# Rebalancing of the attention phase: differential-head statistics moved to GpSimd, with new issue-order edges, priorities and fill counts

A Trainium2 kernel in Tile, reviewed for correctness before it was run.

## The reference

~~~python
import math
import jax, jax.numpy as jnp
from jax import lax
import numpy as np
D_MODEL = 1024
BATCH = 1
SEQ = 512
DEPTH = 1
HEAD_DIM = 64
SWA_HEADS = 8
SWA_KV_HEADS = 2
SWA_GROUP = SWA_HEADS // SWA_KV_HEADS
WINDOW = 128
DIFF_HEADS = 4
DIFF_VDIM = 2 * HEAD_DIM
BLOCK = 128
D_FF = 2816
CONV_WIDTH = 3
RMS_EPS = 1e-6
NEG_INF = -1e30
SWA_Q = SWA_HEADS * HEAD_DIM
SWA_KV = SWA_KV_HEADS * HEAD_DIM
DIFF_QK = DIFF_HEADS * 2 * HEAD_DIM
DIFF_V = DIFF_HEADS * DIFF_VDIM
IN_COLS = SWA_Q + 2 * SWA_KV + 2 * DIFF_QK + DIFF_V + 2 * D_MODEL
kernel_name = "hybrid_swa_sink_diffattn_alibi_convffn_adaln"
def _rmsnorm(x, g):
    xf = x.astype(jnp.float32)
    y = xf * lax.rsqrt(jnp.mean(xf * xf, axis=-1, keepdims=True) + RMS_EPS)
    return (y * g.astype(jnp.float32)).astype(x.dtype)
def _alibi_slopes(n):
    return jnp.array([2.0 ** (-8.0 * (i + 1) / n) for i in range(n)], dtype=jnp.float32)
def _sliding_window_attention(q, k, v, sinks, slopes):
    b, s, _, d = q.shape
    nb = s // BLOCK
    qb = q.reshape(b, nb, BLOCK, SWA_KV_HEADS, SWA_GROUP, d)
    def with_prev(t):
        tb = t.reshape(b, nb, BLOCK, SWA_KV_HEADS, d)
        prev = jnp.concatenate([jnp.zeros_like(tb[:, :1]), tb[:, :-1]], axis=1)
        return jnp.concatenate([prev, tb], axis=2)
    kb, vb = with_prev(k), with_prev(v)
    scores = jnp.einsum('bnqkgd,bnskd->bnkgqs', qb, kb).astype(jnp.float32) * (d ** -0.5)
    qi = jnp.arange(BLOCK)[:, None]
    kj = jnp.arange(2 * BLOCK)[None, :]
    delta = qi + BLOCK - kj
    key_pos = jnp.arange(nb)[:, None, None] * BLOCK - BLOCK + kj[None]
    valid = (delta >= 0) & (delta < WINDOW) & (key_pos >= 0)
    bias = -slopes[:, :, None, None] * delta.astype(jnp.float32)
    scores = jnp.where(valid[None, :, None, None], scores + bias, NEG_INF)
    sink = jnp.broadcast_to(sinks.astype(jnp.float32).reshape(SWA_KV_HEADS, SWA_GROUP, 1, 1),
                            scores.shape[:-1] + (1,))
    probs = jax.nn.softmax(jnp.concatenate([scores, sink], axis=-1), axis=-1)[..., :-1]
    out = jnp.einsum('bnkgqs,bnskd->bnqkgd', probs.astype(v.dtype), vb)
    return out.reshape(b, s, SWA_HEADS * d)
def _diff_attention(q, k, v, lam, lam_init, subln_g, slopes):
    b, s = q.shape[:2]
    nb = s // BLOCK
    qb = jnp.moveaxis(q.reshape(b, nb, BLOCK, DIFF_HEADS, 2, HEAD_DIM), 1, 0)
    key_pos = jnp.arange(s)
    scale = HEAD_DIM ** -0.5
    def block_fn(args):
        qblk, n = args
        scores = jnp.einsum('bqhmd,bshmd->bhmqs', qblk, k).astype(jnp.float32) * scale
        q_pos = n * BLOCK + jnp.arange(BLOCK)
        delta = q_pos[:, None] - key_pos[None, :]
        scores = scores - slopes[:, None, None, None] * delta.astype(jnp.float32)
        scores = jnp.where(delta >= 0, scores, NEG_INF)
        p = jax.nn.softmax(scores, axis=-1)
        a = p[:, :, 0] - lam * p[:, :, 1]
        return jnp.einsum('bhqs,bshe->bqhe', a.astype(v.dtype), v)
    out = lax.map(block_fn, (qb, jnp.arange(nb)))
    out = jnp.moveaxis(out, 0, 1).reshape(b, s, DIFF_HEADS, DIFF_VDIM)
    out = _rmsnorm(out, subln_g) * (1.0 - lam_init)
    return out.reshape(b, s, DIFF_V)
def _conv_ffn(h, w_up, conv_w, conv_b, w_down):
    u = h @ w_up
    a, g = jnp.split(u, 2, axis=-1)
    s = a.shape[1]
    ap = jnp.pad(a, ((0, 0), (CONV_WIDTH - 1, 0), (0, 0)))
    a = ap[:, 0:s] * conv_w[0] + ap[:, 1:s + 1] * conv_w[1] + ap[:, 2:s + 2] * conv_w[2] + conv_b
    return (jax.nn.gelu(a, approximate=False) * g) @ w_down
def setup_inputs(seed: int = 0) -> dict:
    key = jax.random.key(seed)
    ks = jax.random.split(key, 20)
    nrm = lambda k, shape, s: jax.random.normal(k, shape, jnp.float32) * s
    D = D_MODEL
    return {
        "x": nrm(ks[0], (BATCH, SEQ, D), 1.0),
        "c": nrm(ks[1], (BATCH, D), 1.0),
        "w_ada": nrm(ks[2], (DEPTH, D, 6 * D), 0.5 * D ** -0.5),
        "b_ada": nrm(ks[3], (DEPTH, 6 * D), 0.02),
        "norm1_g": 1.0 + nrm(ks[4], (DEPTH, D), 0.02),
        "w_in": nrm(ks[5], (DEPTH, D, IN_COLS), D ** -0.5),
        "swa_sinks": nrm(ks[6], (DEPTH, SWA_HEADS), 1.0),
        "diff_lambda": nrm(ks[7], (DEPTH, 4, HEAD_DIM), 0.1),
        "diff_subln_g": 1.0 + nrm(ks[8], (DEPTH, DIFF_VDIM), 0.02),
        "w_branch_swa": nrm(ks[9], (DEPTH, SWA_Q, D), SWA_Q ** -0.5),
        "w_branch_diff": nrm(ks[10], (DEPTH, DIFF_V, D), DIFF_V ** -0.5),
        "w_out": nrm(ks[11], (DEPTH, D, D), D ** -0.5),
        "norm2_g": 1.0 + nrm(ks[12], (DEPTH, D), 0.02),
        "w_up": nrm(ks[13], (DEPTH, D, 2 * D_FF), D ** -0.5),
        "conv_w": nrm(ks[14], (DEPTH, CONV_WIDTH, D_FF), CONV_WIDTH ** -0.5),
        "conv_b": nrm(ks[15], (DEPTH, D_FF), 0.02),
        "w_down": nrm(ks[16], (DEPTH, D_FF, D), D_FF ** -0.5),
        "final_g": 1.0 + nrm(ks[17], (D,), 0.02),
    }
def reference(x, c, w_ada, b_ada, norm1_g, w_in, swa_sinks, diff_lambda, diff_subln_g,
              w_branch_swa, w_branch_diff, w_out, norm2_g, w_up, conv_w, conv_b, w_down, final_g):
    b, s, _ = x.shape
    sizes = [SWA_Q, SWA_KV, SWA_KV, DIFF_QK, DIFF_QK, DIFF_V, D_MODEL, D_MODEL]
    points = [int(p) for p in np.cumsum(sizes)[:-1]]
    slopes_swa = _alibi_slopes(SWA_HEADS).reshape(SWA_KV_HEADS, SWA_GROUP)
    slopes_diff = _alibi_slopes(DIFF_HEADS)
    cs = jax.nn.silu(c)
    for l in range(DEPTH):
        mod = cs @ w_ada[l] + b_ada[l]
        shift1, scale1, gate1, shift2, scale2, gate2 = [m[:, None, :] for m in jnp.split(mod, 6, axis=-1)]
        h = _rmsnorm(x, norm1_g[l]) * (1.0 + scale1) + shift1
        proj = h @ w_in[l]
        qa, ka, va, qd, kd, vd, ga, gd = jnp.split(proj, points, axis=-1)
        out_a = _sliding_window_attention(
            qa.reshape(b, s, SWA_HEADS, HEAD_DIM),
            ka.reshape(b, s, SWA_KV_HEADS, HEAD_DIM),
            va.reshape(b, s, SWA_KV_HEADS, HEAD_DIM),
            swa_sinks[l], slopes_swa)
        lam_init = 0.8 - 0.6 * math.exp(-0.3 * l)
        lp = diff_lambda[l].astype(jnp.float32)
        lam = jnp.exp(jnp.sum(lp[0] * lp[1])) - jnp.exp(jnp.sum(lp[2] * lp[3])) + lam_init
        out_d = _diff_attention(
            qd.reshape(b, s, DIFF_HEADS, 2, HEAD_DIM),
            kd.reshape(b, s, DIFF_HEADS, 2, HEAD_DIM),
            vd.reshape(b, s, DIFF_HEADS, DIFF_VDIM),
            lam, lam_init, diff_subln_g[l], slopes_diff)
        merged = (jax.nn.sigmoid(ga) * (out_a @ w_branch_swa[l])
                  + jax.nn.sigmoid(gd) * (out_d @ w_branch_diff[l]))
        x = x + gate1 * (merged @ w_out[l])
        h2 = _rmsnorm(x, norm2_g[l]) * (1.0 + scale2) + shift2
        x = x + gate2 * _conv_ffn(h2, w_up[l], conv_w[l], conv_b[l], w_down[l])
    return _rmsnorm(x, final_g)
_drawn_inputs = setup_inputs
def setup_inputs(seed=0):
    import zlib
    import numpy as np
    out = dict(_drawn_inputs(seed))
    spreads = {}
    factors = {'norm1_g': 8.0,
     'swa_sinks': 100.505,
     'diff_lambda': 3.973,
     'diff_subln_g': 27.309,
     'norm2_g': 8.0,
     'conv_b': 22.233,
     'final_g': 24.826}
    for name, (base, spread) in spreads.items():
        noise = np.random.default_rng([zlib.crc32(name.encode()), seed]).standard_normal(out[name].shape)
        drawn = base * np.exp(spread * noise) if base else spread * noise
        out[name] = __import__('jax').numpy.asarray(drawn.astype(out[name].dtype))
    for name, factor in factors.items():
        out[name] = (out[name] * factor).astype(out[name].dtype)
    return out
~~~

## The kernel before

This version passed the check below.

Parts that the change does not touch are left out, as marked.

~~~python
from contextlib import ExitStack
import concourse.bass as bass
import concourse.tile as tile
from concourse import mybir
from concourse.masks import make_identity
from concourse._compat import with_exitstack
F32 = mybir.dt.float32
F32R = mybir.dt.float32r
AF = mybir.ActivationFunctionType
ALU = mybir.AluOpType
PSUM = bass.MemoryType.PSUM
P = 128
D = 1024
S = 512
KT = D // P
NT = S // P
DFF = 2816
FT = DFF // P
EPS = 1e-6
NEG = -1e30
LAM_INIT = 0.2
SWA_PAIRS = 4
DIFF_HEADS = 4
WB = 3
HP = 100000
ST = 6
ADA_LATE = 180
ADA_EVERY = 5
G1_AT = 12
M5_AT = 4
STAT_LAG = (6, 6, 6, 6)
ROW_LAG = (8, 8, 8, 5)
NORM_LAG = (30, 30, 30, 24)
VA_AT = 5
SWA_FILL = (2, 1, 6, 2, 2, 2, 2, 5, 0)
DIFF_FILL = (3, 2, 4, 2)
NCOL = 161
G1COL = NCOL + 16
G2COL = NCOL + 24
TILE_QA, TILE_QD, TILE_KD, TILE_GA, TILE_GD = -2, 2, 6, 10, 18
@with_exitstack
def kernel_body(
    ctx: ExitStack,
    tc: tile.TileContext,
    x: bass.AP,
# ... lines 46 to 60 left out
):
# ... lines 62 to 64 left out
    def pool(name, bufs=1, space=None, stack=ctx):
        kw = {} if space is None else {"space": space}
        return stack.enter_context(tc.tile_pool(name=name, bufs=bufs, reuse_waits="tile", **kw))
    cpool = pool("const")
# ... lines 69 to 72 left out
    def bank(tag, bufs, shape, name, dt=F32):
        return ps.tile(shape, dt, tag=tag, bufs=bufs, name=name)
# ... lines 75 to 79 left out
        return bank("t", 2, list(shape), name)
    def vbank(name, shape=(P, S)):
        return bank("v", 1, list(shape), name)
    def raw_tile(shape, name):
        return wp.tile(shape, F32, tag="raw", bufs=4, name=name)
    def to_rows(dst, lo, n, name):
        turned = vbank(name, (P, P))
        nc.tensor.transpose(turned, cols[:, lo + n - P : lo + n], ident)
        part = cpool.tile([32, P], F32, tag="part", name=name + "p")
        with tc.high_priority(offset=HP):
            nc.scalar.copy(part, turned[96:])
        d = dp.tile([n, P], F32, name=name + "d")
        nc.gpsimd.dma_start(d, part[32 - n :])
        nc.gpsimd.dma_start(dst, d.rearrange("k q -> (k q)").partition_broadcast(P))
    casts, lows, recent = [None], [None], [None, None]
    def split_pair(raw, shape, name):
        hi = wp.tile(shape, F32R, tag="whi", bufs=WB, name=name + "_h")
        lo = wp.tile(shape, F32R, tag="wlo", bufs=WB, name=name + "_l")
        casts[0], lows[0] = split(hi, lo, raw)
        recent[:] = recent[1:] + lows
        return hi, lo
    def split(hi, lo, src):
        return nc.scalar.copy(hi, src), nc.vector.tensor_sub(lo, src, hi.bitcast(F32))
    def mm3(o, lh, ll, rh, rl, start, stop):
        nc.tensor.matmul(o, lh, rh, start=start, stop=False)
        nc.tensor.matmul(o, lh, rl, start=False, stop=False)
        nc.tensor.matmul(o, ll, rh, start=False, stop=stop)
    ident = cpool.tile([P, P], F32, name="ident")
    make_identity(nc, ident)
    ones = cpool.tile([P, P], F32, name="ones")
    nc.gpsimd.memset(ones, 1.0)
    warm = cpool.tile([P, 1], F32, name="warm")
    nc.vector.memset(warm, 0.0)
    nc.scalar.activation(warm, warm, AF.Exp)
    hold = cpool.tile([P, 1], F32, name="hold")
    mhalf = cpool.tile([P, 4], F32, name="mhalf")
    nc.gpsimd.memset(mhalf, -0.5)
    cols = cpool.tile([P, NCOL + 32], F32, name="cols")
    nc.scalar.dma_start(cols[:, :NCOL], columns)
# ... lines 119 to 121 left out
    sink = cpool.tile([P, 8], F32, name="sink")
    lamv = cpool.tile([P, 4, 64], F32, name="lamv")
    def rstd_start(ssq, n, d, wpool, plus=None):
        ms = wpool.tile([P, n], F32, tag="rs_a", bufs=3, name="ms")
        if plus is None:
            nc.vector.tensor_scalar(ms, ssq, 1.0 / d, EPS, ALU.mult, ALU.add)
        else:
            nc.vector.scalar_tensor_tensor(ms, ssq, 1.0 / d, plus, ALU.mult, ALU.add)
        r0 = wpool.tile([P, n], F32, tag="rs_c", bufs=3, name="r0")
        nc.gpsimd.tensor_tensor(r0, ms, mhalf[:, :n], ALU.pow)
        return ms, r0
    def rstd_end(dst, ms, r0, n, wpool):
        t = wpool.tile([P, n], F32, tag="rs_b", bufs=3, name="rt")
        if n == 1:
            nc.vector.scalar_tensor_tensor(t, r0, r0, ms, ALU.mult, ALU.mult)
        else:
            nc.vector.tensor_mul(t, r0, r0)
            nc.vector.tensor_mul(t, t, ms)
        nc.vector.scalar_tensor_tensor(dst, t, -3.0, r0, ALU.add, ALU.mult)
    def root_start(ssq, d, wpool, plus):
        r0 = wpool.tile([P, 1], F32, tag="rs_c", bufs=3, name="r0")
        nc.scalar.activation(r0, ssq, AF.Sqrt, bias=plus, scale=1.0 / d)
        ms = wpool.tile([P, 1], F32, tag="rs_a", bufs=3, name="ms")
        nc.vector.scalar_tensor_tensor(ms, ssq, 1.0 / d, plus, ALU.mult, ALU.add)
        return ms, r0
    def root_end(dst, ms, r0, wpool):
        nc.vector.reciprocal(r0, r0)
        rstd_end(dst, ms, r0, 1, wpool)
    def root_table(behind):
        nc.scalar.activation(warm, behind, AF.Sqrt, scale=0.0)
    def rstd_m2(dst, ssq, n, d, wpool, plus=None):
        rstd_end(dst, *rstd_start(ssq, n, d, wpool, plus), n, wpool)
    def parts_of(n):
        a = big.tile([P, 6, S], F32R, tag=f"h{n}A", name=f"hT{n}A")
        b = big.tile([P, 2, S], F32R, tag=f"h{n}B", name=f"hT{n}B")
        return [a[:, k] for k in range(6)] + [b[:, k] for k in range(2)]
    hTh, hTl = parts_of("h"), parts_of("l")
    p1 = ExitStack()
    pp = pool("p1", stack=p1)
    xT = big.tile([P, KT // 2, 2 * S], F32, tag="qa", name="xT")
    adaw, w0, wts = {}, {}, {}
    def load_ada(k):
        if k % 4 < 2:
            adaw[k] = big.tile([P, 2, D], F32, tag=("outh", "outl")[k % 4], name=f"adaw{k}")
        else:
            adaw[k] = pp.tile([P, 2, D], F32, tag="adaw", bufs=2, name=f"adaw{k}")
# ... lines 168 to 187 left out
    FEATURES = {0: 0, 5: 1, 1: 2, 2: 3}
    TOKENS = {3: 0, 4: 1, 6: 2, 7: 3}
    man = ExitStack()
    man.enter_context(tc.manual_schedule(engines={nc.vector.engine, nc.scalar.engine, nc.tensor.engine, nc.gpsimd.engine}))
    def keep_warm(n):
        for i in range(n):
            nc.tensor.matmul(acc[5][:, :P], ones, ones, start=True, stop=True)
    qsc = cpool.tile([P, 4], F32, name="qsc")
    for i in range(4):
        nc.gpsimd.memset(qsc[0:64, i : i + 1], 2.0 ** (i - 2))
        nc.gpsimd.memset(qsc[64:128, i : i + 1], 2.0 ** (i + 2))
    dsw = cpool.tile([P, 256], F32, name="dsw")
# ... lines 200 to 202 left out
    ddf = cpool.tile([P, 512], F32, name="ddf")
    nc.gpsimd.iota(ddf, [[1, 512]], base=-384, channel_multiplier=-1, allow_small_or_imprecise_dtypes=True)
    nc.gpsimd.affine_select(ddf, ddf, [[-1, 512]], ALU.is_ge, NEG, base=384, channel_multiplier=1)
    eps = cpool.tile([P, 1], F32, name="eps")
    nc.gpsimd.memset(eps, EPS)
    keep_warm(10)
    cs = cpool.tile([P, 8], F32, name="cs")
# ... lines 210 to 213 left out
    csb = big.tile([P, D], F32, tag="row", name="csb")
# ... lines 215 to 222 left out
    cb = cpool.tile([P, 8], F32, name="cb")
    nc.vector.tensor_mul(cb, bsc1, n1g)
    mods = {k: pp.tile([P, 16], F32, tag="mod", bufs=3, name=f"mod{k}") for k in range(KT)}
# ... lines 226 to 232 left out
    def split_hi(k, sl=slice(0, D)):
        pl, nb = (wp, WB) if k % 2 == 0 else (pp, 2)
        if k not in wts:
            wts[k] = [pl.tile([P, D], F32R, tag=g, bufs=nb, name=f"{g}0{k}") for g in ("whi", "wlo")]
# ... lines 237 to 239 left out
    NB = P
    ALL = slice(0, S)
# ... lines 242 to 254 left out
    sqs = [pp.tile([P, 2 * S], F32, tag="sq", bufs=4, name=f"sq{p}") for p in range(KT // 2)]
    HALVES = (slice(0, S // 2), slice(S // 2, S))
# ... lines 257 to 273 left out
    r0 = pp.tile([P, NT], F32, tag="rs_c", bufs=3, name="r0")
    nc.scalar.activation(r0, stat[:, :, 0], AF.Sqrt, bias=eps, scale=1.0 / D)
    ms = pp.tile([P, NT], F32, tag="rs_a", bufs=3, name="ms")
    nc.vector.tensor_scalar(ms, stat[:, :, 0], 1.0 / D, EPS, ALU.mult, ALU.add)
    nc.vector.reciprocal(r0, r0)
    rst = pp.tile([P, NT], F32, name="rst")
# ... lines 280 to 287 left out
    rstb = pp.tile([P, S], F32, name="rstb")
# ... lines 289 to 291 left out
    def h_tile(k, which, sl=ALL):
        if k not in hfs:
            hfs[k] = pp.tile([P, S], F32, tag="hf", bufs=2, name=f"hf{k}")
# ... lines 295 to 349 left out
    va = big.tile([P, NT, P], F32, tag="kvB", name="va")
# ... lines 351 to 354 left out
    qa = big.tile([P, 4, 2, S], F32R, tag="qa", name="qa")
    ka = big.tile([P, 2, 2, S], F32R, tag="kvA", name="ka")
    lower, upper = slice(0, 64), slice(64, P)
    outa = [big.tile([P, 4, S], F32R, tag=f"out{g}", name=f"outa{g}") for g in "hl"]
    def evac(hi, lo, src, scale=None):
        if scale is None:
            nc.scalar.copy(hi, src)
# ... lines 362 to 365 left out
    halves = ((lower, upper), (upper, lower))
    def stack(dst, src, scale, soon=HP, high=True, low=True):
        with tc.high_priority(offset=soon) if soon else ExitStack():
            sc = [scale if isinstance(scale, float) else scale[own] for own, _ in halves]
# ... lines 370 to 377 left out
    def double(dst, src, soon):
        with tc.high_priority(offset=soon):
            for j, (own, _) in enumerate(halves):
                nc.scalar.copy(dst[own, j, 0], src[own])
            for j, (own, _) in enumerate(halves):
                nc.vector.tensor_sub(dst[own, j, 1], src[own], dst[own, j, 0].bitcast(F32))
            for j, (own, other) in enumerate(halves):
                (nc.scalar.copy if j or soon == HP else nc.vector.tensor_copy)(dst[other, j], dst[own, j])
    vv = [big.tile([P, DIFF_HEADS, S], F32R, tag=f"vv{g}", name=f"vv{g}") for g in "hl"]
    vaT = big.tile([P, S], F32, tag="sq2", name="vaT")
    def keep_v(i, parts=(0, 1)):
# ... lines 389 to 391 left out
        if 0 in parts:
            nc.scalar.copy(hi, src)
        if 1 in parts:
            nc.vector.tensor_sub(lo, src, hi.bitcast(F32))
    def load_tile(n, name):
        r = raw_tile([P, KT, P], name)
        nc.sync.dma_start(r, w_tiles[n])
        return split_pair(r, [P, KT, P], name)
    man = ExitStack()
    man.enter_context(tc.manual_schedule(engines={nc.vector.engine, nc.scalar.engine}))
    first_tiles = [load_tile(TILE_QA + i, f"wqa{i}") for i in (2, 3)]
    nc.scalar.copy(ka[lower, 0, 0], acc[0][lower])
    nc.scalar.copy(ka[upper, 1, 0], acc[0][upper])
    nc.vector.tensor_sub(ka[lower, 0, 1], acc[0][lower], ka[lower, 0, 0].bitcast(F32))
    nc.vector.tensor_sub(ka[upper, 1, 1], acc[0][upper], ka[upper, 1, 0].bitcast(F32))
# ... lines 407 to 410 left out
    )
    nc.scalar.copy(ka[upper, 0, 0], acc[0][lower])
    nc.scalar.copy(ka[upper, 0, 1], ka[lower, 0, 1])
    nc.scalar.activation(qa[upper, 0, 1], acc[1][upper], AF.Copy, scale=qsc[upper, 0:1])
    nc.vector.tensor_copy(ka[lower, 1, 0], acc[0][upper])
# ... lines 416 to 420 left out
    keep_v(6, (0,))
    vat_copy = nc.scalar.copy(vaT, acc[5])
    man.close()
    keep_v(4, (0,))
    keep_v(7, (0,))
    def turn_va():
        pv = tbank("pva")
        for t in range(NT):
            nc.tensor.transpose(pv[:, t * P : (t + 1) * P], vaT[:, t * P : (t + 1) * P], ident)
        with tc.high_priority(offset=2 * HP):
            nc.scalar.copy(va.rearrange("p t d -> p (t d)"), pv)
    with tc.issue_after(tiles[KT - 1, 0].ins):
        nsink = cpool.tile([P, 8], F32, name="nsink")
        nc.vector.tensor_scalar_mul(nsink, sink, -1.0)
    man = ExitStack()
    man.enter_context(tc.manual_schedule(engines={nc.tensor.engine}))
    units, loaded, later = [], [], []
    current, tick, behind_dve = [], [0], []
    def prefetch(most=2):
        while units and len(loaded) < most:
            load, run = units.pop(0)
            loaded.append((load(), run))
    def fill(n):
        for _ in range(n):
            if not current:
                prefetch(2 if tick[0] else 1)
                if loaded:
                    wts, run = loaded.pop(0)
                    current.append(run(wts))
                    if tick[0]:
                        prefetch()
# ... lines 452 to 464 left out
            if tick[0] >= ADA_LATE and tick[0] % ADA_EVERY == 0:
                next(ada, None)
    def after(n, fn):
        later.append([n, fn])
    def steps(o, wts, rhs, nk, k0=0, cl=slice(0, P)):
        wh, wl = wts
# ... lines 471 to 476 left out
        pass
    def swa_scores(i, n0):
        if n0 == 0:
            c = pairs[i] = Pair()
            c.nm, c.lsum, c.es = (
                ap.tile([P, 2, NT], F32, tag=t, bufs=2, name=f"{t}{i}") for t in ("nm", "lsum", "es")
            )
            c.sb = [ap.tile([P, 2, P], F32, tag="st0", bufs=2, name=f"st{i}_0")]
            c.sb += [ap.tile([P, 2, 256], F32, tag="st", bufs=ST, name=f"st{i}_{n}") for n in range(1, NT)]
            c.pT = []
        c = pairs[i]
        sps = {j: sbank(f"sw{i}_{n0}_{j}", (P, 2, 256)) for j in range(2)}
        order = [(j, n) for j in range(2) for n in (n0, n0 + 1)]
        for j, n in order if i == 0 or n0 else order[::2] + order[1::2]:
            w = P if n == 0 else 2 * P
            k0 = max(0, n - 1) * P
            qs, ks = slice(n * P, (n + 1) * P), slice(k0, k0 + w)
            for b in range(2):
                nc.tensor.matmul(sps[j][:, n - n0, :w], qa[:, i, j, qs], ka[:, j, b, ks], start=b == 0, stop=b == 1)
        for j in range(2):
            for n in (n0, n0 + 1):
                w = P if n == 0 else 2 * P
                with tc.high_priority(offset=HP):
                    h = i + 4 * j
                    c.last = nc.vector.tensor_tensor_reduce(
                        c.sb[n][:, j, :w], sps[j][:, n - n0, :w], dsw[:, 256 - w : 256], -(2.0 ** -(h + 1)),
                        nsink[:, h : h + 1], ALU.add, ALU.min, c.nm[:, j, n : n + 1],
                    )
    def swa_softmax(i):
        with tc.high_priority(offset=HP):
            c = pairs[i]
            for j in range(2):
                h = i + 4 * j
                nc.scalar.activation(c.es[:, j], c.nm[:, j], AF.Exp, bias=sink[:, h : h + 1])
                for n in range(NT):
                    w = P if n == 0 else 2 * P
                    nc.scalar.activation(
                        c.sb[n][:, j, :w], c.sb[n][:, j, :w], AF.Exp, bias=c.nm[:, j, n : n + 1], scale=-1.0,
                        accum_out=c.lsum[:, j, n : n + 1],
                    )
                nc.vector.tensor_add(c.lsum[:, j], c.lsum[:, j], c.es[:, j])
# ... lines 518 to 521 left out
    def swa_transpose(i, j):
        c = pairs[i]
        pt = ap.tile([P, 1024], F32, tag=("aTh", "aTl")[j], bufs=2, name=f"pT{i}_{j}")
        for b in range(2):
            wb = 512 if b == 0 else 384
            tp = tbank(f"tp{i}_{j}_{b}")
            for m in range(wb // P):
                kb, n = 2 * b + m // 2, 2 * b + m // 2 + m % 2
                off = (kb - max(0, n - 1)) * P
                nc.tensor.transpose(tp[:, m * P : (m + 1) * P], c.sb[n][:, j, off : off + P], ident)
            with tc.high_priority(offset=2 * HP):
                c.copy = nc.scalar.copy(pt[:, b * 512 : b * 512 + wb], tp[:, :wb])
        c.pT.append(pt)
    def swa_values(i):
        o = (vbank, sbank)[i % 2](f"oa{i}")
        for kb in (0, 2, 1, 3):
            w = P if kb == 3 else 2 * P
            for j in range(2):
                hd = slice(64 * j, 64 * j + 64)
                nc.tensor.matmul(
                    o[hd, kb * P : kb * P + w], va[:, kb, hd], pairs[i].pT[j][:, kb * 256 : kb * 256 + w],
                    start=kb == 0, stop=kb == 3, skip_group_check=True,
                )
        evac(outa[0][:, i], outa[1][:, i], o)
    heads = {}
    def add_q(i):
        def q(wts):
            o = fbank(f"pqa{i}")
            yield from steps(o, wts, hT, KT)
            stack(qa[:, i], o, qsc[:, i : i + 1])
        units.append((None, q))
    def add_head(h):
        def q(wts):
            t = heads[h] = ap.tile([P, 6, S], F32R, tag="qk", bufs=2, name=f"qk{h}")
            o = fbank(f"pq{h}")
            yield from steps(o, wts, hT, KT)
            stack(t[:, 0:2], o, 2.0 ** (2 * h - 1), HP if h > 1 else HP // 2)
        def k(wts):
            t = heads[h]
            o = fbank(f"pk{h}")
            yield from steps(o, wts, hT, KT)
            double(t[:, 2:6].rearrange("p (j b) s -> p j b s", b=2), o, HP if h > 1 else HP // 2)
        for run, n in ((q, TILE_QD), (k, TILE_KD)):
            units.append((lambda n=n: load_tile(n + h, f"w{n}_{h}"), run))
    AW = 384
    def diff_scores(*ss):
        ops = []
        for s in ss:
# ... lines 570 to 575 left out
            for m in range(2):
                for b in range(2):
                    nc.tensor.matmul(
                        sps[m], t[:, m, n * P : (n + 1) * P], t[:, 2 + 2 * m + b, :w], start=b == 0, stop=b == 1
                    )
            ops.append((s, sps, w))
        for s, sps, w in ops:
            h, n = divmod(s, NT)
            mx = ap.tile([P, 2], F32, tag="dmx", bufs=3, name=f"dmx{h}_{n}")
            pm = []
            for m in range(2):
                st = ap.tile([P, w], F32, tag="st", bufs=ST, name=f"sd{h}_{n}_{m}")
                with tc.high_priority(offset=HP):
                    nc.vector.tensor_tensor_reduce(
                        st, sps[m], ddf[:, 512 - w : 512], -(2.0 ** (-2 * (h + 1))), 3e38, ALU.add, ALU.min,
                        mx[:, m : m + 1],
                    )
                pm.append(st)
            scored[s] = mx, pm
    def diff_softmax(s):
        with tc.high_priority(offset=HP):
            h, n = divmod(s, NT)
            mx, pm = scored[s]
            if n == 0:
                sums[h] = ap.tile([P, 2, NT], F32, tag="dls", bufs=2, name=f"dls{h}")
            l0, l1 = (sums[h][:, m, n : n + 1] for m in range(2))
            for m in range(2):
                nc.scalar.activation(
                    pm[m], pm[m], AF.Exp, bias=mx[:, m : m + 1], scale=-1.0, accum_out=(l0, l1)[m]
                )
            nc.vector.reciprocal(l1, l1)
            nc.vector.scalar_tensor_tensor(l1, l0, nlam, l1, ALU.mult, ALU.mult)
            end = nc.vector.scalar_tensor_tensor(pm[0], pm[1], l1, pm[0], ALU.mult, ALU.add)
            probs[s] = pm[0]
        return end
    def diff_transpose(s):
        h, n = divmod(s, NT)
        if n == 0:
            aTs[h] = [ap.tile([P, 1664], F32R, tag=g, bufs=2, name=f"{g}{h}") for g in ("aTh", "aTl")]
        tp = tbank(f"td{h}_{n}")
        for k in range(n + 1):
            nc.tensor.transpose(tp[:, k * P : (k + 1) * P], probs[s][:, k * P : (k + 1) * P], ident)
        hi, lo = (a.rearrange("p (b q) -> p b q", q=P)[:, n : 4 * n + 1 : 3] for a in aTs[h])
        with tc.high_priority(offset=HP):
            evac(hi, lo, tp[:, : (n + 1) * P].rearrange("p (k q) -> p k q", q=P))
    def diff_values(h):
        aTh, aTl = aTs[h]
# ... lines 623 to 630 left out
        sq = big.tile([P, S], F32, tag="sq2", name=f"sq{h}")
        of = big.tile([P, S], F32, tag=("kvA", "kvB")[h % 2], name=f"of{h}")
        nc.scalar.activation(sq, o, AF.Square)
        nc.scalar.activation(of, o, AF.Copy, scale=sublnc)
        def stats():
            pss = vbank(f"pss{h}", (P, NT))
            for n in range(NT):
                nc.tensor.matmul(pss[:, n : n + 1], sq[:, n * P : (n + 1) * P], ones[:, 0:1], start=True, stop=True)
            rs = cols[:, NCOL + NT * h : NCOL + NT * h + NT]
            l0, e0 = sums[h][:, 0], sums[h][:, 1]
            nc.vector.scalar_tensor_tensor(e0, l0, EPS, l0, ALU.mult, ALU.mult)
            with tc.high_priority(offset=HP):
                rstd_m2(rs, pss, NT, P, ap, plus=e0)
            last = h == DIFF_HEADS - 1
            rb = big.tile([P, S], F32, tag="sq2", name="rb3") if last else ap.tile([P, S], F32, tag="rb", name=f"rb{h}")
            def spread():
                with ExitStack() as place:
                    for b in recent:
                        place.enter_context(tc.issue_after(b.ins))
                    nc.vector.tensor_mul(of, of, rb)
                with tc.high_priority(offset=HP):
                    split(vv[0][:, h], vv[1][:, h], of)
            after(ROW_LAG[h], lambda: to_rows(rb, NCOL + NT * h, NT, f"rs{h}"))
            after(NORM_LAG[h], spread)
        after(STAT_LAG[h], stats)
    def ada_behind(op):
# ... lines 657 to 659 left out
    late_mod = cpool.tile([P, 32], F32, name="late_mod")
    def ada_rows():
        for idx in range(32):
            r = raw_tile([P, D], f"ra{idx}")
            nc.sync.dma_start(r, w_ada_t[2 * D + idx * P : 2 * D + (idx + 1) * P, :])
            with ExitStack() as place:
                place.enter_context(tc.high_priority(offset=HP // 2))
                for b in behind_dve or recent:
                    place.enter_context(tc.issue_after(b.ins))
                nc.vector.tensor_tensor_reduce(r, r, csb, 1.0, 0.0, ALU.mult, ALU.add, late_mod[:, idx : idx + 1])
            yield
    pair_w = {}
    def add_gate_a(j):
        def gate(wts):
            o = fbank(f"pga{j}")
            yield from steps(o, wts, hT, KT)
            with tc.high_priority(offset=HP):
                nc.scalar.activation(ta[:, j], o, AF.Tanh, scale=0.5)
        def load():
# ... lines 679 to 683 left out
                        wba[256 * a : 256 * a + 256, j * P : (j + 2) * P].rearrange("(i p) n -> p i n", p=64),
                    )
                pair_w["a"] = split_pair(r, [P, 4, 2 * P], f"wba{j}")
            return pair_w["a"]
        def branch(wts):
            o = fbank(f"pA{j}")
            rhs = [[outa[b][:, k] for k in range(4)] for b in range(2)]
            yield from steps(o, wts, rhs, 4, cl=slice(j % 2 * P, j % 2 * P + P))
            nc.vector.scalar_tensor_tensor(ta[:, j], ta[:, j], 1.0, o, ALU.add, ALU.mult)
        units.append((lambda: load_tile(TILE_GA + j, f"wga{j}"), gate))
        units.append((load, branch))
    pairs, firsts, scored, probs, aTs, sums = {}, {}, {}, {}, {}, {}
    ada = ada_rows()
    for i in (2, 3):
        add_q(i)
        loaded.append((first_tiles[i - 2], units.pop()[1]))
    add_head(0)
    add_head(1)
    with tc.issue_after(vat_copy.ins):
        fill(SWA_FILL[0])
        swa_scores(0, 0)
        with tc.issue_after(pairs[0].last.ins):
            fill(SWA_FILL[1])
            swa_scores(0, 2)
    with tc.issue_after(pairs[0].last.ins), tc.issue_after(vat_copy.ins):
        with tc.high_priority(offset=HP):
            keep_v(6, (1,))
            keep_v(4, (1,))
# ... lines 712 to 714 left out
        lp = cpool.tile([P, 2, 64], F32, tag="part", name="lp")
        ls = cpool.tile([P, 2], F32, name="ls")
        nlam = cpool.tile([P, 1], F32, name="nlam")
# ... lines 718 to 721 left out
        nc.vector.tensor_scalar_add(nlam, nlam, -LAM_INIT)
        fill(VA_AT)
        turn_va()
        fill(SWA_FILL[2] - VA_AT)
    for i in range(SWA_PAIRS):
        more = i + 1 < SWA_PAIRS
        if more:
            swa_scores(i + 1, 0)
        fill(SWA_FILL[3])
        swa_transpose(i, 0)
        fill(SWA_FILL[4] + i % 2)
        swa_transpose(i, 1)
        if more:
            swa_scores(i + 1, 2)
        fill(SWA_FILL[5])
        if more:
            swa_softmax(i + 1)
            ada_behind(pairs[i + 1].end)
        fill(SWA_FILL[6])
        if i % 2:
            swa_values(i - 1)
            swa_values(i)
        fill(SWA_FILL[7 + i % 2])
    while units or loaded or current:
        fill(1)
    ta = big.tile([P, KT, S], F32, tag="qa", name="ta")
    for j in range(2):
# ... lines 749 to 751 left out
    diff_softmax(1)
    with tc.issue_after(pairs[SWA_PAIRS - 1].copy.ins):
        fill(DIFF_FILL[0])
    for s in range(4 * DIFF_HEADS):
        h, n = divmod(s, NT)
        if n == 3 and h < 2:
            waiting = units[:]
            units.clear()
            add_head(h + 2)
            units.extend(waiting)
        if n == 0 and h:
            for j in ((2,), (3,), (4, 5))[h - 1]:
                add_gate_a(j)
        fill(DIFF_FILL[1])
        nxt = {0: (), 1: (s + 1,), 2: (s + 1,), 3: (s + 1, s + 2)}[n] if s < 15 else ()
        if nxt:
            diff_scores(*nxt)
        fill(DIFF_FILL[2])
        diff_transpose(s)
        for z in nxt:
            end = diff_softmax(z)
        if nxt:
            ada_behind(end)
        if n == 0 and h:
            fill(1)
            diff_values(h - 1)
            fill(DIFF_FILL[3] - 1)
    for j in range(6, KT):
        add_gate_a(j)
    fill(4)
    diff_values(DIFF_HEADS - 1)
    while units or loaded or current:
        fill(1)
    at.close()
    bp = pool("mlp")
    def gpart(i, shape, name, dt=F32):
        if i < 2:
            return big.tile(shape, dt, tag=("vvh", "vvl")[i], name=name)
        return bp.tile(shape, dt, tag=f"gT{i}", name=name)
    mg = [[bp.tile([P, 2, S], F32R, tag="gx", bufs=5, name=f"mg{i}{b}") for b in "hl"] for i in range(2)]
    mg += [[bp.tile([P, 2, S], F32R, tag="gx", bufs=5, name="mg2h"), bp.tile([P, 2, S], F32R, tag="y", name="mg2l")]]
    mg += [[bp.tile([P, 2, S], F32R, tag="fgb", name="mg3h"), gpart(5, [P, 2, S], "mg3l", F32R)]]
# ... lines 794 to 800 left out
    nc.vector.tensor_scalar_mul(g1c, g1c, 0.5)
    after(G1_AT, lambda: to_rows(g1b, G1COL, KT, "g1"))
    def add_gate_d(j):
        def gate(wts):
            o = fbank(f"pgd{j}")
            yield from steps(o, wts, hT, KT)
            tds[j] = tdall[:, j % 3]
            nc.scalar.activation(tds[j], o, AF.Tanh, scale=0.5)
        units.append((lambda: load_tile(TILE_GD + j, f"wgd{j}"), gate))
    def add_merge(j):
        def load():
            if j % 2 == 0:
                r = raw_tile([P, 4, 2 * P], f"wbd{j}")
                nc.sync.dma_start(r, wbd[:, j * P : (j + 2) * P].rearrange("(i p) n -> p i n", p=P))
                if j % 4:
                    wb = bp.tile([P, 2, 4, 2 * P], F32R, tag="m5w", name=f"wbd{j}")
                else:
                    wb = gpart(3, [P, 2, 4, 2 * P], f"wbd{j}", F32R)
                wh, wl = wb[:, 0], wb[:, 1]
                casts[0], lows[0] = split(wh, wl, r)
                recent[:] = recent[1:] + lows
                pair_w["d"] = wh, wl
            return pair_w["d"]
        def branch(wts):
# ... lines 825 to 827 left out
            td = tds[j]
            merged.append(nc.vector.scalar_tensor_tensor(td, td, 1.0, o, ALU.add, ALU.mult))
            nc.vector.tensor_add(td, td, ta[:, j])
            split(mgh[j], mgl[j], td)
        units.append((load, branch))
    for j in range(KT):
        add_gate_d(j)
        if j:
            add_merge(j - 1)
    add_merge(KT - 1)
    while units or loaded or current or later:
        fill(1)
    root_table(tds[KT - 1][:, 0:1])
    for _ in ada:
        fill(1)
    while later:
        fill(1)
    man.close()
    def brow(dst, src):
        nc.gpsimd.dma_start(dst, src.partition_broadcast(P))
    TAIL = 3
    xnp = [gpart(i, [P, 2, D], f"xn{i}") for i in range(2)]
# ... lines 850 to 853 left out
    g2row = big.tile([P, D], F32, tag="row", name="g2row")
    with tc.manual_schedule(engines={nc.tensor.engine}):
        to_rows(g2row, G2COL, KT, "g2")
    g2b = [g2row[:, hf * S : (hf + 1) * S] for hf in range(2)]
    x1 = big.tile([P, NT, D], F32, tag="qa", name="x1")
    for t in range(NT):
        nc.sync.dma_start(x1[:, t], xd[t * P : (t + 1) * P, :])
    def eight(name):
# ... lines 862 to 866 left out
        ]
    def load_rows(src, k, name, gate):
        r = raw_tile([P, D], name)
        nc.sync.dma_start(r, src[k * P : (k + 1) * P, :])
        nc.vector.tensor_mul(r, r, gate)
        return split_pair(r, [P, D], name)
    def tok_proj(acc, lh, ll, wts, nk, done, half_done=None):
        def step(k, t, hfs=(0, 1)):
            wh, wl = wts[k]
# ... lines 876 to 894 left out
    bh = big.tile([P, 3, 4, 256], F32R, tag="hhA", name="bh")
    bl = big.tile([P, 3, 4, 256], F32R, tag="hlA", name="bl")
# ... lines 897 to 905 left out
    def add_and_stat(acc, dst, x, wpool, name):
        ss = []
        for hf in range(2):
            sl = slice(hf * S, (hf + 1) * S)
            nc.vector.tensor_add(dst[:, sl], x[:, sl], acc[hf])
            sq = wpool.tile([P, S], F32, tag="sq2", bufs=1, name=f"sq{name}{hf}")
            s1 = wpool.tile([P, 1], F32, tag="ss2", bufs=8, name=f"ss{name}{hf}")
# ... lines 913 to 916 left out
        rs = wpool.tile([P, 1], F32, tag="rs2", bufs=4, name=f"rs{name}")
        rstd_m2(rs, ss[1], 1, D, wpool, plus=ss[0])
        return rs
    NPR, H = FT // 2, S // 2
# ... lines 921 to 924 left out
    early_w = [
        big.tile([P, 2, 4, 256], F32R, tag=g, name=f"early{i}") for i, g in enumerate(("kvA", "kvB", "outh", "outl"))
    ]
    W, R = {}, {}
# ... lines 929 to 933 left out
    def gx4(name):
        return bp.tile([P, 4, 256], F32, tag="gx", bufs=5, name=name)
# ... lines 936 to 943 left out
    SRC = dict(p1="a11", m5="s1", m6="s1", p2="a12", m7="s3", p3="s1", p4="a22")
# ... lines 945 to 947 left out
    def cast_w(J, name):
        W[J, name] = [
            wp.tile([P, 4, 256], F32R, tag=g, bufs=WB, name=f"{name}_{J}_{g}") for g in ("whi", "wlo")
        ]
        nc.scalar.copy(W[J, name][0], R[J, SRC[name]])
    def low_w(J, name):
        hi, lo = W[J, name]
        nc.vector.tensor_sub(lo, R[J, SRC[name]], hi.bitcast(F32))
    def prep(J, name, dst=None):
        if dst is not None:
            W[J, name] = dst
# ... lines 959 to 978 left out
    m5w = bp.tile([P, 2, 4, 256], F32R, tag="m5w", name="m5w")
# ... lines 980 to 983 left out
    tt = [
        big.tile([P, 2, 4, 256], F32R, tag=g, name=f"t{i + 1}") for i, g in enumerate(("kvA", "kvB", "outh", "outl"))
    ]
    b11, b21 = (big.tile([P, 4, 256], F32, tag=f"h{g}B", name=f"braw{n}") for g, n in (("h", "11"), ("l", "21")))
# ... lines 988 to 991 left out
    T = dict(
# ... lines 993 to 1030 left out
    def behind(J, name):
        o = [] if name == "c22" else psum(J, name)
        g2 = g22[:, J % 2] if name in ("m5", "m7", "c22") else None
        if name == "p1":
            av[J] = big.tile([P, 2, S], F32, tag=("hhB", "hlB")[J % 2], name=f"a{J}")
# ... lines 1036 to 1071 left out
    def square2(t, hfs=(0, 1)):
        for hf in hfs:
            sq = big.tile([P, S], F32, tag="sq2", name=f"sqo{t}{hf}")
            ssq[t, hf] = bp.tile([P, 1], F32, tag="ss2", bufs=8, name=f"sso{t}{hf}")
# ... lines 1076 to 1080 left out
    def norm_b(t):
        rs = bp.tile([P, 1], F32, tag="rs2", bufs=4, name=f"rso{t}")
        root_end(rs, *r2[t], bp)
        xns[t] = xnp[t // 2][:, t % 2]
        return rs
    def norm_c(t, rs):
        nc.vector.tensor_scalar_mul(xns[t], x1[:, t], rs)
    def norm_halves(t, rs):
        nc.vector.tensor_scalar_mul(xns[t][:, :S], x1[:, t, :S], rs)
        nc.scalar.activation(xns[t][:, S:], x1[:, t, S:], AF.Copy, scale=rs)
    def turn2(t, g):
# ... lines 1092 to 1097 left out
        return tp
    def mod_one(dst, tp, g, kk, on_vector=False):
        k = 2 * g + kk
        if on_vector:
# ... lines 1102 to 1202 left out
    fgb = bp.tile([P, D], F32, tag="fgb", name="fgbr")
    pairs2 = bp.tile([P, 2 * S], F32, tag="y", name="pairs2")
# ... lines 1205 to 1352 left out
    cbuf = [big.tile([P, 2048], F32, tag=g, name=f"chain_{g}") for g in ("kvA", "kvB", "outh", "outl")]
# ... lines 1354 to 1357 left out
    s2 = big.tile([P, NPR, H], F32, tag="hhA", name="s2")
    s4 = big.tile([P, NPR, H], F32, tag="hlA", name="s4")
    second = {g: big.tile([P, 2, S], F32, tag=t, name=f"b22_{g}") for g, t in enumerate(("hhB", "hlB"))}
# ... lines 1361 to 1400 left out
    def square(t, hf):
        sq = big.tile([P, S], F32, tag="sq2", name=f"sqd{t}{hf}")
        s1 = bp.tile([P, 1], F32, tag="ss2", bufs=8, name=f"ssd{t}{hf}")
# ... lines 1404 to 1409 left out
    def stat_end(t):
        rs = bp.tile([P, 1], F32, tag="rs2", bufs=4, name=f"rsd{t}")
        root_end(rs, *parts[t], bp)
        return rs
    def res(t, hf):
        return x1[:, t, hf * S : (hf + 1) * S]
    def gate(hf):
        return g2b[hf]
    def after_pass(name):
        V = nc.vector
# ... lines 1420 to 1478 left out
    def last_square(u, sl=slice(0, S)):
        sq = big.tile([P, S], F32, tag="sq2", name=f"sqe{u}_{sl.start}")
        s1 = bp.tile([P, 1], F32, tag="ss2", bufs=8, name=f"sse{u}_{sl.start}")
        nc.scalar.activation(sq[:, sl], res(2 + u, 0)[:, sl], AF.Square, accum_out=s1)
        return s1
    def partial(s1, plus=EPS):
        nc.vector.tensor_scalar(s1, s1, 1.0 / D, plus, ALU.mult, ALU.add)
        return s1
    def last_final(u, rs):
        nc.vector.scalar_tensor_tensor(res(2 + u, 0), res(2 + u, 0), rs, fgb[:, :S], ALU.mult, ALU.mult)
        nc.sync.dma_start(od[(2 + u) * P : (3 + u) * P, :S], res(2 + u, 0))
    def last_scale2(u, rs, q):
        nc.scalar.activation(res(2 + u, 1), e2[:, u], AF.Copy, scale=rs)
        q.dma_start(od[(2 + u) * P : (3 + u) * P, S:], res(2 + u, 1))
    def last_rows(todo):
# ... lines 1494 to 1511 left out
        rs0 = bp.tile([P, 1], F32, tag="rs2", bufs=4, name="rse0")
# ... lines 1513 to 1521 left out
        rs1 = bp.tile([P, 1], F32, tag="rs2", bufs=4, name="rse1")
# ... lines 1523 to 1527 left out
    def prepare(i, g):
# ... lines 1529 to 1531 left out
        wh = wp.tile([P, n, S], F32R, tag="whi", bufs=WB, name=f"{name}wh{g}")
        wl = wp.tile([P, n, S], F32R, tag="wlo", bufs=WB, name=f"{name}wl{g}")
        ax = bp.tile([P, 2, n, H], F32R, tag="gx", bufs=5, name=f"{name}a{g}")
# ... lines 1535 to 1541 left out
        ops[i, g] = ah, al, wh, wl
    def multiply(i, g, u, sl=slice(0, S), o=None, fresh=False):
        name, bank2 = passes[i][:2]
        ah, al, wh, wl = ops[i, g]
# ... lines 1546 to 1555 left out
    NG = len(grp)
    HOLD = 3
    EACH = {3: (0, 2, 2, 2, 1, 1), 4: (0, 0, 1, 1, 2, 2), 5: (0, 0, 2, 2, 2, 2), 6: (0, 0, 2, 2, 3, 3)}
# ... lines 1559 to 1577 left out
_INS = [
# ... lines 1579 to 1581 left out
_OUTS = [((1, 512, 1024), "float32")]
def kernel(**inputs):
# ... lines 1584 to 1605 left out
    for name in _INS:
        a = _np.ascontiguousarray(laid[name])
        arrays[f"in_{name}_dram"] = a
        args.append(nc.dram_tensor(f"in_{name}_dram", a.shape, mybir.dt.from_np(a.dtype), kind="ExternalInput").ap())
    for i, (shape, dtype) in enumerate(_OUTS):
        dt = mybir.dt.from_np(_np.dtype(dtype))
        args.append(nc.dram_tensor(f"out_{i}_dram", shape, dt, kind="ExternalOutput").ap())
# ... lines 1613 to 1617 left out
~~~

## The change

The change shortens stalls in the two attention stages. The small per-head statistics after the differential values move from the Vector engine to GpSimd, so the Vector queue stays free for score reductions and weight splits. The next sliding-window softmax is placed on the Scalar engine behind the first transposed copy of the current pair, and the row copy and the first gate load get a higher priority. Fill counts and the normalisation lag are retuned so that independent matmuls cover the remaining waits.

~~~diff
--- before.py
+++ after.py
@@ -29,9 +29,9 @@
 G1_AT = 12
 M5_AT = 4
 STAT_LAG = (6, 6, 6, 6)
 ROW_LAG = (8, 8, 8, 5)
-NORM_LAG = (30, 30, 30, 24)
+NORM_LAG = (34, 34, 34, 24)
 VA_AT = 5
 SWA_FILL = (2, 1, 6, 2, 2, 2, 2, 5, 0)
 DIFF_FILL = (3, 2, 4, 2)
 NCOL = 161
@@ -85,9 +85,9 @@
     def to_rows(dst, lo, n, name):
         turned = vbank(name, (P, P))
         nc.tensor.transpose(turned, cols[:, lo + n - P : lo + n], ident)
         part = cpool.tile([32, P], F32, tag="part", name=name + "p")
-        with tc.high_priority(offset=HP):
+        with tc.high_priority(offset=2 * HP):
             nc.scalar.copy(part, turned[96:])
         d = dp.tile([n, P], F32, name=name + "d")
         nc.gpsimd.dma_start(d, part[32 - n :])
         nc.gpsimd.dma_start(dst, d.rearrange("k q -> (k q)").partition_broadcast(P))
@@ -482,9 +482,9 @@
                 ap.tile([P, 2, NT], F32, tag=t, bufs=2, name=f"{t}{i}") for t in ("nm", "lsum", "es")
             )
             c.sb = [ap.tile([P, 2, P], F32, tag="st0", bufs=2, name=f"st{i}_0")]
             c.sb += [ap.tile([P, 2, 256], F32, tag="st", bufs=ST, name=f"st{i}_{n}") for n in range(1, NT)]
-            c.pT = []
+            c.pT, c.copies = [], [None, None]
         c = pairs[i]
         sps = {j: sbank(f"sw{i}_{n0}_{j}", (P, 2, 256)) for j in range(2)}
         order = [(j, n) for j in range(2) for n in (n0, n0 + 1)]
         for j, n in order if i == 0 or n0 else order[::2] + order[1::2]:
@@ -502,10 +502,12 @@
                         c.sb[n][:, j, :w], sps[j][:, n - n0, :w], dsw[:, 256 - w : 256], -(2.0 ** -(h + 1)),
                         nsink[:, h : h + 1], ALU.add, ALU.min, c.nm[:, j, n : n + 1],
                     )
     def swa_softmax(i):
-        with tc.high_priority(offset=HP):
+        with tc.high_priority(offset=HP), ExitStack() as place:
             c = pairs[i]
+            if i:
+                place.enter_context(tc.issue_after(pairs[i - 1].copies[0].ins))
             for j in range(2):
                 h = i + 4 * j
                 nc.scalar.activation(c.es[:, j], c.nm[:, j], AF.Exp, bias=sink[:, h : h + 1])
                 for n in range(NT):
@@ -529,9 +531,9 @@
                 kb, n = 2 * b + m // 2, 2 * b + m // 2 + m % 2
                 off = (kb - max(0, n - 1)) * P
                 nc.tensor.transpose(tp[:, m * P : (m + 1) * P], c.sb[n][:, j, off : off + P], ident)
             with tc.high_priority(offset=2 * HP):
-                c.copy = nc.scalar.copy(pt[:, b * 512 : b * 512 + wb], tp[:, :wb])
+                c.copy = c.copies[j] = nc.scalar.copy(pt[:, b * 512 : b * 512 + wb], tp[:, :wb])
         c.pT.append(pt)
     def swa_values(i):
         o = (vbank, sbank)[i % 2](f"oa{i}")
         for kb in (0, 2, 1, 3):
@@ -637,11 +639,17 @@
             for n in range(NT):
                 nc.tensor.matmul(pss[:, n : n + 1], sq[:, n * P : (n + 1) * P], ones[:, 0:1], start=True, stop=True)
             rs = cols[:, NCOL + NT * h : NCOL + NT * h + NT]
             l0, e0 = sums[h][:, 0], sums[h][:, 1]
-            nc.vector.scalar_tensor_tensor(e0, l0, EPS, l0, ALU.mult, ALU.mult)
+            nc.gpsimd.tensor_tensor(e0, l0, l0, ALU.mult)
+            nc.gpsimd.tensor_scalar_mul(e0, e0, EPS)
             with tc.high_priority(offset=HP):
-                rstd_m2(rs, pss, NT, P, ap, plus=e0)
+                ms, r0 = rstd_start(pss, NT, P, ap, plus=e0)
+                t = ap.tile([P, NT], F32, tag="rs_b", bufs=3, name="rt")
+                nc.gpsimd.tensor_tensor(t, r0, r0, ALU.mult)
+                nc.gpsimd.tensor_tensor(t, t, ms, ALU.mult)
+                nc.gpsimd.tensor_scalar_add(t, t, -3.0)
+                nc.gpsimd.tensor_tensor(rs, t, r0, ALU.mult)
             last = h == DIFF_HEADS - 1
             rb = big.tile([P, S], F32, tag="sq2", name="rb3") if last else ap.tile([P, S], F32, tag="rb", name=f"rb{h}")
             def spread():
                 with ExitStack() as place:
@@ -689,9 +697,12 @@
             o = fbank(f"pA{j}")
             rhs = [[outa[b][:, k] for k in range(4)] for b in range(2)]
             yield from steps(o, wts, rhs, 4, cl=slice(j % 2 * P, j % 2 * P + P))
             nc.vector.scalar_tensor_tensor(ta[:, j], ta[:, j], 1.0, o, ALU.add, ALU.mult)
-        units.append((lambda: load_tile(TILE_GA + j, f"wga{j}"), gate))
+        def load_gate():
+            with ExitStack() if j else tc.high_priority(offset=HP):
+                return load_tile(TILE_GA + j, f"wga{j}")
+        units.append((load_gate, gate))
         units.append((load, branch))
     pairs, firsts, scored, probs, aTs, sums = {}, {}, {}, {}, {}, {}
     ada = ada_rows()
     for i in (2, 3):
@@ -765,18 +776,17 @@
         fill(DIFF_FILL[1])
         nxt = {0: (), 1: (s + 1,), 2: (s + 1,), 3: (s + 1, s + 2)}[n] if s < 15 else ()
         if nxt:
             diff_scores(*nxt)
-        fill(DIFF_FILL[2])
+        fill(DIFF_FILL[2] + (n == 0))
         diff_transpose(s)
         for z in nxt:
             end = diff_softmax(z)
         if nxt:
             ada_behind(end)
         if n == 0 and h:
-            fill(1)
+            fill(DIFF_FILL[3])
             diff_values(h - 1)
-            fill(DIFF_FILL[3] - 1)
     for j in range(6, KT):
         add_gate_a(j)
     fill(4)
     diff_values(DIFF_HEADS - 1)
~~~

## The check

The check is the build for the chip, then a run in the instruction-level simulator with its race detector on. The run must end, and the outputs must be finite and agree with the reference within bounds. The ways it can end:

A. it passes
B. a data race: two accesses to the same memory (SBUF, PSUM or DRAM) that nothing orders, a PSUM bank conflict among them
C. a semaphore race: a wait that different increments can meet, or an increment or clear that is not ordered with a wait and can change what the wait sees
D. deadlock or hang: instructions wait on each other for ever, whether the build finds the cycle, the simulator stops, or the run times out
E. NaN or inf turns up in an output or on the way
F. wrong values: finite, but they differ from the reference by more than the check allows
G. a read of memory that was never written or still holds another tile's data, or an access out of bounds
H. the build refuses the kernel: no space, an operand or instruction that the hardware rules do not allow, or a check of the builder such as low-precision accumulation
I. the chip stops the program with an error

## The review, before the run

**Lag against pool lifetime and the `rb` slot.** This is the riskiest part. `rb{h}` lives in `ap` for h < 3 and is read by `spread` at `NORM_LAG` ticks after `stats`. The pool ends at `at.close()`.

- A head now spans (2+5+2)+6+6+6 = 27 ticks; it was 26.
- Call the tick of `diff_values(h)` V. `stats` runs at V+6 and `spread(h)` at V+40.
- `stats(h+1)` runs at V+33 and `to_rows(h+1)`, the first write of `rb{h+1}`, at V+41. So `spread(h)` is traced one tick before the next row write. Tile assigns the slot at that write, not at the `tile()` call.
- For h = 2, after V come 18 ticks (s = 13 to 15), then `fill(4)`, then the drain of gates 6 and 7. Eight steps per gate and four per branch give 24 steps, 20 of them after the `fill(4)`.
- `at.close()` therefore comes at V+42, after `spread(2)` at V+40. The margin is two ticks. The step counts are inferred, because the body of `steps` is not shown.
- Nine and five ticks per unit would have left head 3 unfinished at `diff_scores(12, 13)` in the earlier version, which passed. Longer units would only delay the close.
- `rb3` lives in `big`, so `spread(3)` after the close is unaffected.

**Other tiles tied to the lags.**
- `of{h}` shares `kvA`/`kvB` with `of{h+2}`. `spread(0)` at V0+40 precedes `diff_values(2)` at V0+54. `spread(1)` at V1+40 precedes `diff_values(3)` at V1+49.
- `sums[h]` (`dls`, two slots) is last used by `stats(h)`, about six ticks after the values. `sums[h+2]` is first written two steps later still.
- `sq{h}` is read in `stats(h)` before `sq{h+1}` or `rb3` is written.
- `vv[..][:, h]` is overwritten only after `diff_values(h)`. The first merge starts about 36 ticks after `diff_values(3)`, and `spread(3)` is traced at 30. That distance did not change.

**Fill counts.** There are four more ticks in the loop. Head 2 is queued at s=3 behind about 2 steps and needs 16; at least 23 ticks pass before `diff_scores(8, 9)`. Head 3 needs about 19 and has 29. Some ticks at s=11 and s=15 find no unit. `if loaded:` guards that case. `whi`/`wlo` hold at most three live pairs at each prefetch point.

**GpSimd statistics.** `ms` still comes from `nc.vector.scalar_tensor_tensor` in `rstd_start`, so the PSUM tile `pss` is read by the Vector engine. `l0`, `e0`, `r0`, `ms`, `t` and `rs` are all SBUF. This respects the rule on the Trainium skill's PSUM page that GpSimd cannot touch PSUM. Every operand is [128, 4], and `mhalf` is four wide.

The in-place chains `e0` and `t` are ordered by Tile's dependency tracking. `e0` overwrites `sums[h][:, 1]` only after the tracked softmax readers.

The arithmetic is unchanged: (r0²·ms − 3)·r0, and l0²·EPS with one rounding moved. `rs` writes columns 161+4h onward. The 128-column window of `to_rows` ends exactly at that head's last column, so it reads nothing unwritten.

**Softmax edge.** `swa_softmax(i+1)` is called after `swa_transpose(i, 0)` in the same trip, so `pairs[i].copies[0]` is already set, to the b=1 copy. i = 0 is skipped. That copy needs transposes of pair i, a `t` bank and a `pT` slot freed by `swa_values(i-2)`. None depends on softmax i+1, so there is no cycle. The edge adds order only; data semaphores remain.

**Tensor order.** The Tensor engine is in program order. The `turned` transpose now waits on the GpSimd chain, which needs only the earlier `pss` matmuls and the softmax sums. The one-slot `v` bank is taken in the order `pss`, `turned`, and each has a reader that can finish.

**Priorities.** `2 * HP` on the row copy and `HP` on the first gate load reorder ready work only. First writes within `raw`, `whi` and `wlo` stay in code order. `j` is a function parameter, so `load_gate` binds it correctly.

**Ada rows.** Fourteen rows are issued by `ada_behind`, more than the eight `gate1` rows needed first. The rest follow by tick or in the final `for _ in ada`.

The place that deserves the least trust is `NORM_LAG` 34, with margins of one and two ticks.

A 88%, B 1%, C 1%, D 4%, E 0.5%, F 1.5%, G 2%, H 1.5%, I 0.5%.

Forecast: A.

## The result

The version passed the check. It also gave the right result on a Trainium2 chip.

## An earlier try

An earlier version of this change deadlocked:

~~~text
DeadlockException: Deadlock detected!
Tile x1_2833 (needed by I-2834, InstDMACopy from kernel.py::869) is waiting for a slot of tag 'qa' of pool 'big' (bufs=1); all of that tag's slots are held by ta_1225.
Tile ra18_2442 (needed by I-2443, InstDMACopy from kernel.py::673) is waiting for a slot of tag 'raw' of pool 'w' (bufs=4); all of that tag's slots are held by ra15_2368, ra16_2387, ra17_2422, wbd0_2350.
If the tiles on a line above must be live at the same time, raise bufs= for their tag or give some of them another tag.
  line 1622, in kernel: with tile.TileContext(nc) as tc:
~~~

From that version to this one:

~~~diff
--- before.py
+++ after.py
@@ -24,19 +24,19 @@
 WB = 3
 HP = 100000
 ST = 6
 ADA_LATE = 180
 ADA_EVERY = 5
 G1_AT = 12
 M5_AT = 4
 STAT_LAG = (6, 6, 6, 6)
 ROW_LAG = (8, 8, 8, 5)
-NORM_LAG = (38, 38, 38, 24)
+NORM_LAG = (34, 34, 34, 24)
 VA_AT = 5
 SWA_FILL = (2, 1, 6, 2, 2, 2, 2, 5, 0)
 DIFF_FILL = (3, 2, 4, 2)
 NCOL = 161
 G1COL = NCOL + 16
 G2COL = NCOL + 24
 TILE_QA, TILE_QD, TILE_KD, TILE_GA, TILE_GD = -2, 2, 6, 10, 18
 @with_exitstack
 def kernel_body(
@@ -85,24 +85,23 @@
     def to_rows(dst, lo, n, name):
         turned = vbank(name, (P, P))
         nc.tensor.transpose(turned, cols[:, lo + n - P : lo + n], ident)
         part = cpool.tile([32, P], F32, tag="part", name=name + "p")
         with tc.high_priority(offset=2 * HP):
             nc.scalar.copy(part, turned[96:])
         d = dp.tile([n, P], F32, name=name + "d")
         nc.gpsimd.dma_start(d, part[32 - n :])
         nc.gpsimd.dma_start(dst, d.rearrange("k q -> (k q)").partition_broadcast(P))
-    casts, lows, recent, ends = [None], [None], [None, None], []
+    casts, lows, recent = [None], [None], [None, None]
     def split_pair(raw, shape, name):
         hi = wp.tile(shape, F32R, tag="whi", bufs=WB, name=name + "_h")
         lo = wp.tile(shape, F32R, tag="wlo", bufs=WB, name=name + "_l")
-        with tc.issue_after(ends[0].ins) if ends else ExitStack():
-            casts[0], lows[0] = split(hi, lo, raw)
+        casts[0], lows[0] = split(hi, lo, raw)
         recent[:] = recent[1:] + lows
         return hi, lo
     def split(hi, lo, src):
         return nc.scalar.copy(hi, src), nc.vector.tensor_sub(lo, src, hi.bitcast(F32))
     def mm3(o, lh, ll, rh, rl, start, stop):
         nc.tensor.matmul(o, lh, rh, start=start, stop=False)
         nc.tensor.matmul(o, lh, rl, start=False, stop=False)
         nc.tensor.matmul(o, ll, rh, start=False, stop=stop)
     ident = cpool.tile([P, P], F32, name="ident")
@@ -377,19 +376,19 @@
                     dst[other, j], src[own], sc[j], dst[own, j].bitcast(F32), ALU.mult, ALU.subtract
                 )
     def double(dst, src, soon):
         with tc.high_priority(offset=soon):
             for j, (own, _) in enumerate(halves):
                 nc.scalar.copy(dst[own, j, 0], src[own])
             for j, (own, _) in enumerate(halves):
                 nc.vector.tensor_sub(dst[own, j, 1], src[own], dst[own, j, 0].bitcast(F32))
             for j, (own, other) in enumerate(halves):
-                (nc.scalar.copy if soon == HP else nc.vector.tensor_copy)(dst[other, j], dst[own, j])
+                (nc.scalar.copy if j or soon == HP else nc.vector.tensor_copy)(dst[other, j], dst[own, j])
     vv = [big.tile([P, DIFF_HEADS, S], F32R, tag=f"vv{g}", name=f"vv{g}") for g in "hl"]
     vaT = big.tile([P, S], F32, tag="sq2", name="vaT")
     def keep_v(i, parts=(0, 1)):
         t = TOKENS[i] * P
         hi, lo = (v[:, :, t : t + P] for v in vv)
         src = acc[i].rearrange("p (h d) -> p h d", d=P)
         if 0 in parts:
             nc.scalar.copy(hi, src)
         if 1 in parts:
@@ -693,19 +692,22 @@
                         wba[256 * a : 256 * a + 256, j * P : (j + 2) * P].rearrange("(i p) n -> p i n", p=64),
                     )
                 pair_w["a"] = split_pair(r, [P, 4, 2 * P], f"wba{j}")
             return pair_w["a"]
         def branch(wts):
             o = fbank(f"pA{j}")
             rhs = [[outa[b][:, k] for k in range(4)] for b in range(2)]
             yield from steps(o, wts, rhs, 4, cl=slice(j % 2 * P, j % 2 * P + P))
             nc.vector.scalar_tensor_tensor(ta[:, j], ta[:, j], 1.0, o, ALU.add, ALU.mult)
-        units.append((lambda: load_tile(TILE_GA + j, f"wga{j}"), gate))
+        def load_gate():
+            with ExitStack() if j else tc.high_priority(offset=HP):
+                return load_tile(TILE_GA + j, f"wga{j}")
+        units.append((load_gate, gate))
         units.append((load, branch))
     pairs, firsts, scored, probs, aTs, sums = {}, {}, {}, {}, {}, {}
     ada = ada_rows()
     for i in (2, 3):
         add_q(i)
         loaded.append((first_tiles[i - 2], units.pop()[1]))
     add_head(0)
     add_head(1)
     with tc.issue_after(vat_copy.ins):
@@ -769,28 +771,27 @@
             add_head(h + 2)
             units.extend(waiting)
         if n == 0 and h:
             for j in ((2,), (3,), (4, 5))[h - 1]:
                 add_gate_a(j)
         fill(DIFF_FILL[1])
         nxt = {0: (), 1: (s + 1,), 2: (s + 1,), 3: (s + 1, s + 2)}[n] if s < 15 else ()
         if nxt:
             diff_scores(*nxt)
-        fill(DIFF_FILL[2])
+        fill(DIFF_FILL[2] + (n == 0))
         diff_transpose(s)
         for z in nxt:
-            ends[:] = [diff_softmax(z)]
+            end = diff_softmax(z)
         if nxt:
-            ada_behind(ends[0])
+            ada_behind(end)
         if n == 0 and h:
             fill(DIFF_FILL[3])
             diff_values(h - 1)
-    ends.clear()
     for j in range(6, KT):
         add_gate_a(j)
     fill(4)
     diff_values(DIFF_HEADS - 1)
     while units or loaded or current:
         fill(1)
     at.close()
     bp = pool("mlp")
     def gpart(i, shape, name, dt=F32):
~~~

## Which parts matter

Each of these was run through the same check:

- the change without its part at lines 33 to 33 (from `NORM_LAG = (30, 30, 30, 24)`) of the kernel before: passed the check

## Why

**Lag against the close of `ap`.** `rb{h}` (h < 3) is read by `nc.vector.tensor_mul(of, of, rb)`. Because `spread` is placed behind the splits in `recent`, its releasing read must not come when one of them is an mlp weight split that takes over the space of `rb{h}` freed at `at.close()`. Let V be the tick of `diff_values(2)`.

- `spread(2)` falls at V + 6 + 34 = V+40.
- The close falls at V + 18 + 4 + 20 = V+42. This counts eight steps per gate and four per branch, which is inferred because the body of `steps` is left out.

**The earlier try fits this count.** With `NORM_LAG` 38 the same sum gives V+44, two ticks after the close.

In code order the tiles of its report are `ta_1225`, `wbd0_2350`, `ra15_2368`, `ra16_2387`, `ra17_2422`, `ra18_2442` and `x1_2833`. The holder `ta` comes first and the waiter `x1` last. `ra18` waits for a `raw` slot held by `wbd0` and three earlier rows. `x1` waits for `ta`, which the merges still have to read.

The link the report does not print is inferred as follows.

1. The first tick after the close prefetches `wgd0`, `wgd1` and then `wbd0`. `recent[:] = recent[1:] + lows` then holds the low split of `wbd0`.
2. A `spread(2)` traced on the next tick, while that split is still in `recent`, is placed behind it by `tc.issue_after(b.ins)`.
3. The split writes `gpart(3, ...)` in the new pool, whose space may still be held by `rb2`, which only `spread(2)` releases. If so, that is a cycle.
4. The `ra` rows use `behind_dve or recent`, so they can stand behind the same split.

At lag 34, by this count, `spread(2)` sees only older splits and this cycle cannot form.

**What the lag run shows.** The change without its lag line (30, so `spread(2)` at V+36) also passed. The new value is therefore not needed to pass this check; by the count above, the lag has to keep `spread(2)` on the early side of the close, and other limits (such as `spread` coming after the `to_rows` that writes its `rb`) still hold.

**The `rb` slot between heads.** For h = 0 and 1, with V now the tick of `diff_values(h)`, a head takes 27 ticks, so `spread(h)` at V+40 precedes `to_rows` of the next head at V+41; `rb3` is in `big`. In the earlier try a head took 26 ticks and the order was reversed (V+44 against V+40). The report names no `rb` tile, so that reversal alone is not shown to be fatal. The later write would simply wait for the earlier read.

**GpSimd statistics.** The only read of `pss` stays in `rstd_start` as `nc.vector.scalar_tensor_tensor(ms, ssq, 1.0 / d, plus, ALU.mult, ALU.add)`. All GpSimd operands of this chain are [128, 4] regions of SBUF tiles, and Tile orders the chains on `e0` and `t`. The result is still (r0²·ms − 3)·r0. Moving the `ms` step to GpSimd as well would have put a PSUM operand on an engine that cannot reach PSUM (not run).

**Softmax edge.** `place.enter_context(tc.issue_after(pairs[i - 1].copies[0].ins))` needs the copy to be traced already, and `swa_transpose(i, 0)` precedes `swa_softmax(i + 1)` in each trip. Pair i−1's copy depends on nothing in softmax i. Called ahead of that transpose, `copies[0]` would still be `None` and tracing would fail (not run).

**Not settled.** The earlier try differed in more than the lag: `ends` edges on the splits, the copies in `double`, the priority of the first gate load and one fill count. Lag 38 alone was not run. The `ends` list was cleared after the loop, so no later split got an edge from it, and it never covered the `wbd0` split, which does not go through `split_pair`; its edges are the weaker suspect. The exact tick at which the lag breaks is not shown.

## On a chip

This version also gave the right result on a Trainium2 chip, so no open difference in values is shown. The Trainium skill's GPSIMD Engine Reference says consecutive Pool instructions do not order the eight cores against each other; here, by the code, each step of the new chain reads the same partitions it writes, and Tile places the waits. Whether the change saves time is not shown, and one chip run does not cover every timing.

## The review in hindsight

The forecast was right. The deciding step was counting ticks from `diff_values(2)`: "`at.close()` therefore comes at V+42, after `spread(2)` at V+40". It also named `NORM_LAG` 34 as the place to trust least. The earlier try at 38 lands at V+44 by the same count, which supports both the number and the choice.

There are two real flaws. The review put the one-tick gap before the next `rb` write beside the two-tick gap before the close as if they were equal dangers. By the code shown, crossing the first makes a DMA wait for a read that does not depend on it. The earlier try crossed it, and its report lists no `rb` tile.

The review also did not say how crossing the close would fail. The order edge of the inferred cycle can be read from `place.enter_context(tc.issue_after(b.ins))` in `spread` together with `recent[:] = recent[1:] + lows` in `add_merge`; its space link, from `rb2` to the new pool, stays an inference.

## What to carry to other kernels

When a delayed callback reads a tile of a pool that is closed later, count the ticks to the callback and to the close after every change of a lag or a fill count. Check what the callback is ordered behind if it lands on the wrong side: an edge to "the most recent" instruction changes its target as code moves, and can point at work waiting for the callback's own tile. Distinguish a late release that only makes a writer wait from one that closes a cycle. When arithmetic moves to GpSimd, find each PSUM operand and keep that step on another engine.
